# A change to a kernel

A Trainium2 kernel in raw Bass. Each change is traced through the code before it is run; then its result is given, and at the end why.

## The inputs

From the reference program:

~~~python
D_MODEL = 1024
BATCH = 1
SEQ = 512
DEPTH = 2
N_A_LAYERS = DEPTH // 2
N_B_LAYERS = DEPTH - N_A_LAYERS
NORM_EPS = 1e-6
RWKV_HEAD = 64
RWKV_HEADS = D_MODEL // RWKV_HEAD
DECAY_LORA = max(32, int(round(1.8 * (D_MODEL ** 0.5) / 32)) * 32)
AAA_LORA = max(32, int(round(1.8 * (D_MODEL ** 0.5) / 32)) * 32)
GATE_LORA = max(32, int(round(0.6 * (D_MODEL ** 0.8) / 32)) * 32)
GN_EPS = RWKV_HEAD * 1e-5
N_SHIFT_MIX = 6
DIL_PATTERNS = ((128, 1), (512, 4), (2048, 16))
N_DIL_GROUPS = len(DIL_PATTERNS)
DIL_HEADS = 8
DIL_HEAD_DIM = 64
Q_WIDTH = N_DIL_GROUPS * DIL_HEADS * DIL_HEAD_DIM
ATTN_OUT_WIDTH = DIL_HEADS * DIL_HEAD_DIM
N_EXPERT_GROUPS = 4
EXPERTS_PER_GROUP = 4
N_EXPERTS = N_EXPERT_GROUPS * EXPERTS_PER_GROUP
TOP_K_INNER = 2
EXPERT_HIDDEN = D_MODEL // 2
kernel_name = "yoco_rwkv7_dilated_hmoe"
~~~

The reference program's inputs, by name, type and shape:

~~~text
x: float32 [1, 512, 1024]
norm_mix_g: float32 [2, 1024]
norm_ffn_g: float32 [2, 1024]
rwkv_mu: float32 [1, 6, 1024]
rwkv_w_r: float32 [1, 1024, 1024]
rwkv_w_k: float32 [1, 1024, 1024]
rwkv_w_v: float32 [1, 1024, 1024]
rwkv_w0: float32 [1, 1024]
rwkv_w1: float32 [1, 1024, 64]
rwkv_w2: float32 [1, 64, 1024]
rwkv_a0: float32 [1, 1024]
rwkv_a1: float32 [1, 1024, 64]
rwkv_a2: float32 [1, 64, 1024]
rwkv_g1: float32 [1, 1024, 160]
rwkv_g2: float32 [1, 160, 1024]
rwkv_k_k: float32 [1, 1024]
rwkv_k_a: float32 [1, 1024]
rwkv_r_k: float32 [1, 16, 64]
rwkv_ln_w: float32 [1, 1024]
rwkv_ln_b: float32 [1, 1024]
rwkv_w_o: float32 [1, 1024, 1024]
kv_norm_g: float32 [1024]
w_kv: float32 [1024, 3072]
attn_w_q: float32 [1, 1024, 1536]
attn_w_o: float32 [1, 512, 1024]
moe_w_grp: float32 [2, 1024, 4]
moe_b_grp: float32 [2, 4]
moe_w_exp: float32 [2, 1024, 16]
moe_b_exp: float32 [2, 16]
moe_w_gate: float32 [2, 16, 1024, 512]
moe_w_up: float32 [2, 16, 1024, 512]
moe_w_down: float32 [2, 16, 512, 1024]
final_norm_g: float32 [1024]
~~~

## The kernel

This version passes the check below. Parts that the changes do not touch are left out, as marked.

~~~python
import concourse.bass as bass
from concourse import mybir
from contextlib import ExitStack
fp32 = mybir.dt.float32
i32 = mybir.dt.int32
fp32r = mybir.dt.float32r
ALU = mybir.AluOpType
ACT = mybir.ActivationFunctionType
AX = mybir.AxisListType
P = 128
T = 512
D = 1024
J = T // P
KT = D // P
HD = 64
H = D // HD
LORA = 64
GLORA = 160
C = 64
NC = T // C
SLAB = 4096
# ... lines 22 to 24 left out
MU, W0, A0, KK_, KA_, RK_, GMIX, GFFN, GKV = 0, 48, 56, 64, 72, 80, 88, 104, 120
class Chain:
    def __init__(self, eng, sem):
        self.eng, self.sem, self.base, self.n = eng, sem, 0, 0
# ... lines 29 to 38 left out
        self.before, self.per = self.base + self.n, per
# ... lines 40 to 52 left out
    def sb(self, name, shape, dt=fp32):
        return self.enter_context(self.nc.sbuf_tensor(self.stage + name, shape, dt))
    def ps(self, name, shape, dt=fp32):
        return self.enter_context(self.nc.psum_tensor(self.stage + name, shape, dt))
    def sem(self, name):
        self.sems.append(self.nc.alloc_semaphore(self.stage + name))
        return self.sems[-1]
def rwkv_project(nc, io, g, rw):
    with Scope(nc, "project") as s:
# ... lines 62 to 64 left out
        ring = [s.sb(f"ring{i}", [P, SLAB]) for i in range(2)]
        lh = s.sb("lora_hidden", [P, 2, T])
        parrow = s.sb("parrow", [P, P])
        ss = s.sb("ss", [P, J])
# ... lines 69 to 72 left out
        xhat = k[:, :, :].rearrange("p a b -> p (a b)").rearrange("p (j d) -> p j d", j=J)
# ... lines 74 to 83 left out
        bank = g["bank"]
        x_in, par_in, lora_g, lora_wa = map(s.sem, ["x_in", "par_in", "lora_g", "lora_wa"])
        slab_in = [s.sem(f"slab_in{i}") for i in range(2)]
        sumsq, rms, rstd_ok, xhat_ok = map(s.sem, ["sumsq", "rms", "rstd_ok", "xhat_ok"])
        par_tr, par_ok, tr, ev_t, xx_ok, zero_ok = map(s.sem, ["par_tr", "par_ok", "tr", "ev_t", "xx_ok", "zero_ok"])
        mixed, unit, ev_act, ev_dve, g_stored, v_stored = map(s.sem, ["mixed", "unit", "ev_act", "ev_dve", "g_stored", "v_stored"])
        order = [("g", 5), ("v", 3), ("w", 1), ("a", 4), ("k", 2), ("r", 0)]
# ... lines 91 to 96 left out
        def evacuated(eng, u):
            eng.wait_ge(ev_act if allk[u] == "A" else ev_dve, allk[:u + 1].count(allk[u]))
        block = s.enter_context(nc.Block())
        @block.sync
        def _(sp):
            sp.dma_start(xtok, io["x"].rearrange("b (j p) d -> p (b j) d", p=P)).then_inc(x_in, 16)
            rows = [(MU, io["rwkv_mu"].rearrange("a m (k c) -> (a m k) c", c=P)), (W0, io["rwkv_w0"].rearrange("a (k c) -> (a k) c", c=P)),
# ... lines 104 to 140 left out
        def _(pe):
# ... lines 142 to 144 left out
            for kt in range(KT):
                if kt == KT - 1:
                    pe.wait_ge(par_ok, 1)
                for j in range(J):
                    last = nc.tensor.transpose(bank[kt][:, P * j:P * j + P], xhat[:, j, P * kt:P * kt + P], g["ident"][:, :])
                last.then_inc(tr, 1)
            seen = set()
            def begin(u):
# ... lines 153 to 157 left out
            for i, (name, mu) in enumerate(order):
# ... lines 159 to 164 left out
                if name == "g":
                    pe.wait_ge(lora_g, 48)
                    for m, (lo, n) in enumerate([(0, P), (P, GLORA - P)]):
                        b = begin(u)
                        for kt in range(KT):
                            mix(kt)
                            last = nc.tensor.matmul(b[0:n, :], g1[:, kt, lo:lo + n], x[:, kt, :], start=kt == 0, stop=kt == KT - 1)
# ... lines 172 to 182 left out
                elif name == "v":
                    for j in range(J):
                        for half in range(2):
# ... lines 186 to 189 left out
                            for kt in range(KT):
                                mix(kt)
                                last = nc.tensor.matmul(b[:, :], x[:, kt, P * j:P * j + P], wv[:, kt, :], start=kt == 0, stop=kt == KT - 1)
                            last.then_inc(unit, 1)
                            u += 1
                elif name in "wa":
# ... lines 196 to 199 left out
                    for kt in range(KT):
                        mix(kt)
                        last = nc.tensor.matmul(b[0:LORA, :], l1[:, kt, :], x[:, kt, :], start=kt == 0, stop=kt == KT - 1)
# ... lines 203 to 210 left out
                else:
                    for m in range(KT):
# ... lines 213 to 217 left out
                        for kt in range(KT):
                            mix(kt)
                            last = nc.tensor.matmul(b[:, :], wm[:, kt, P * (m % 4):P * (m % 4) + P], x[:, kt, :], start=kt == 0, stop=kt == KT - 1)
# ... lines 221 to 276 left out
            nc.vector.tensor_copy(g["par"][:, :], bank[7][:, 0:P]).then_inc(par_ok, 1)
# ... lines 278 to 286 left out
                nc.vector.tensor_scalar(xT[:, kt, 1:T + 1], bank[kt][:, :], g["par"][:, GMIX + kt:GMIX + kt + 1], None, ALU.mult).then_inc(ev_t, 1)
# ... lines 288 to 301 left out
                    nc.vector.scalar_tensor_tensor(out=xm[i % 2][:, kt, :], in0=xx[:, kt, :], scalar=g["par"][:, MU + KT * mu + kt:MU + KT * mu + kt + 1],
                                                   in1=xT[:, kt, 1:T + 1], op0=ALU.mult, op1=ALU.add).then_inc(mixed, 1)
# ... lines 304 to 306 left out
def rwkv_operands(nc, io, g, rw):
    with Scope(nc, "operands") as s:
# ... lines 309 to 312 left out
        bank = g["bank"]
        small, n_ok, sq_ok, sum_ok, root_ok, cs_ok, ex_ok = map(s.sem, ["small", "n_ok", "sq_ok", "sum_ok", "root_ok", "cs_ok", "ex_ok"])
        rcp, nn_ok, rate_ok, k_ok, rk_ok, bonus_mm, order, exp_ok = map(s.sem, ["rcp", "nn_ok", "rate_ok", "k_ok", "rk_ok", "bonus_mm", "dve_order", "exp_ok"])
        block = s.enter_context(nc.Block())
        @block.vector
        def _(dve):
            ch = Chain(dve, order)
            par = g["par"]
# ... lines 321 to 350 left out
            for m in range(KT):
                dve.wait_ge(nn_ok, m + 1)
                last = nc.vector.scalar_tensor_tensor(out=a[:, m, :], in0=n[:, m, :], scalar=-1.0, in1=a[:, m, :], op0=ALU.mult, op1=ALU.mult)
# ... lines 354 to 373 left out
        def _(pe):
# ... lines 375 to 379 left out
            for m in range(KT):
                pe.wait_ge(rk_ok, m + 1)
                for j in range(J):
                    last = nc.tensor.matmul(bank[0][:, H * j + 2 * m:H * j + 2 * m + 2], tmp[:, m, j:T:J], hsel[:, m, :], start=True, stop=True)
            last.then_inc(bonus_mm, 1)
def rwkv_chunks(nc, io, g, rw):
    PAIRS, GP = H // 2, 4
    with Scope(nc, "chunks") as s:
# ... lines 388 to 394 left out
        be = s.sb("be", [P, PAIRS, 2, C])
# ... lines 396 to 400 left out
        bank = g["bank"]
        names = ["ar_ok", "bk_ok", "bks_ok", "lh_ok", "mm_done", "n_done", "t_done", "tm_ok", "me_ok", "ne_ok", "te_ok", "q_ok", "nq_done", "nt_done", "td_ok", "nd_ok",
                 "nq_ev", "nt_ev", "o1_done", "z_ev", "yp_ev", "fe_done", "fe_ev_d", "fe_ev_a", "o2_done", "so_ev", "dec_ok", "v_in", "y_st"]
        sem = {x: s.sem(x) for x in names}
        setup, zeroed, turn = s.sem("setup"), s.sem("zeroed"), s.sem("turn")
        heads = lambda b: slice(b, H, 2)
        half = lambda b: slice(C * b, C * b + C)
# ... lines 408 to 419 left out
        def _(sp):
            for x in ["v_in", "y_st"]:
                sp.sem_inc(sem[x], 1)
            with sp.Fori(0, NC) as c:
                wait = waiter(sp, c)
                wait("o2_done", 2, 0)
                src = io["v_dram"][bass.ds(c * C, C), :]
# ... lines 427 to 432 left out
        def _(pool):
# ... lines 434 to 439 left out
            with pool.Fori(0, NC) as c:
# ... lines 441 to 444 left out
                at = bass.ds(c * C, C)
# ... lines 446 to 473 left out
        def _(act):
# ... lines 475 to 477 left out
            with act.Fori(0, NC) as c:
                wait = waiter(act, c)
                for b in range(2):
                    wait("t_done", 2, b + 1)
                    src = bank[6 + b][:, :].rearrange("p (m r k) -> p m r k", m=GP, r=2)
# ... lines 483 to 491 left out
                for lv in range(5):
                    for gr in range(2):
                        wait("nt_done", 10, 2 * lv + gr + 1)
                        src = bank[4 + gr][:, 0:GP * C].rearrange("p (h t) -> p h t", h=GP)
# ... lines 496 to 506 left out
        def _(dve):
# ... lines 508 to 513 left out
            with dve.Fori(0, NC) as c:
# ... lines 515 to 523 left out
                for lv in range(6):
                    for gr in range(2):
                        wait("nq_done", 12, 2 * lv + gr + 1)
                        b = bank[6 + gr][:, :].rearrange("p (h x t) -> p h x t", h=GP, x=2)
                        at = pairs(gr)
# ... lines 529 to 563 left out
        def _(pe):
# ... lines 565 to 570 left out
            with pe.Fori(0, NC) as c:
# ... lines 572 to 582 left out
                for q in QUARTERS:
                    for place in range(GP * q, GP * q + GP):
                        h, par = head(place)
# ... lines 586 to 590 left out
                for place in range(H):
                    h, par = head(place)
# ... lines 593 to 641 left out
def rwkv_finish(nc, io, g, rw):
    h = g["h"]
    with Scope(nc, "finish") as s:
        big = lambda x: rw[x][:, :, :].rearrange("p a b -> p (a b)").rearrange("p (j d) -> p j d", j=J)
        y, v, gate, sq, zT = big("r"), big("k"), big("w"), big("a"), rw["n"]
        ring = [rw[x][:, :, :] for x in ["e1", "e2"]]
# ... lines 648 to 650 left out
        bank = g["bank"]
        y_in, vg_in, h_in, wo_in, order, mu_ok, cent_ok, sq_ok, var_ok, root_ok = map(
            s.sem, ["y_in", "vg_in", "h_in", "wo_in", "order", "mu_ok", "cent_ok", "sq_ok", "var_ok", "root_ok"])
        rstd_ok, normed, z_ok, tr, ev_a, ev_d, o_done, h_ok, pool_order, ln_in = map(
            s.sem, ["rstd_ok", "normed", "z_ok", "tr", "ev_a", "ev_d", "o_done", "h_ok", "pool_order", "ln_in"])
# ... lines 656 to 670 left out
        def _(dve):
# ... lines 672 to 682 left out
            for j in range(J):
# ... lines 684 to 686 left out
                nc.vector.reciprocal(var[:, j, :], var[:, j, :]).then_inc(rstd_ok, 1)
# ... lines 688 to 692 left out
            for kt in range(1, KT, 2):
                dve.wait_ge(tr, kt + 1)
                nc.vector.tensor_copy(zT[:, kt, :], bank[kt][:, :]).then_inc(ev_d, 1)
            dve.wait_ge(h_in, 16)
            for u in range(2 * J):
                dve.wait_ge(o_done, u + 1)
                hh = h[:, u // 2, 512 * (u % 2):512 * (u % 2) + 512]
                nc.vector.tensor_tensor(hh, bank[u][:, :], hh, ALU.add).then_inc(h_ok, 1)
        @block.gpsimd
        def _(pool):
            ch = Chain(pool, pool_order)
            pool.wait_ge(ln_in, 32)
            for j in range(J):
                pool.wait_ge(rstd_ok, j + 1)
# ... lines 707 to 710 left out
        def _(act):
            for j in range(J):
                act.wait_ge(cent_ok, j + 1)
                nc.scalar.activation(sq[:, j, :], y[:, j, :], ACT.Square).then_inc(sq_ok, 1)
            for j in range(J):
                act.wait_ge(var_ok, j + 1)
                nc.scalar.activation(var[:, j, :], var[:, j, :], ACT.Sqrt, scale=1.0 / HD, bias=g["eps"][:, 1:2]).then_inc(root_ok, 1)
            for kt in range(0, KT, 2):
                act.wait_ge(tr, kt + 1)
                nc.scalar.activation(zT[:, kt, :], bank[kt][:, :], ACT.Copy).then_inc(ev_a, 1)
        @block.tensor
        def _(pe):
            pe.wait_ge(z_ok, J)
            for kt in range(KT):
                for j in range(J):
                    last = nc.tensor.transpose(bank[kt][:, P * j:P * j + P], y[:, j, P * kt:P * kt + P], g["ident"][:, :])
                last.then_inc(tr, 1)
            pe.wait_ge(ev_a, KT // 2)
            pe.wait_ge(ev_d, KT // 2)
            pe.wait_ge(wo_in, 32)
            for u in range(2 * J):
                for kt in range(KT):
                    last = nc.tensor.matmul(bank[u][:, :], zT[:, kt, P * (u // 2):P * (u // 2) + P], ring[u % 2][:, kt, :], start=kt == 0, stop=kt == KT - 1)
                last.then_inc(o_done, 1)
def moe(nc, io, g, layer):
    h, bank = g["h"], g["bank"]
    NE, NG, EG = 16, 4, 4
    FH = D // 2
    SPLITS = 4
    PIECE = 2048
    with Scope(nc, f"moe{layer}") as s:
# ... lines 742 to 744 left out
        raw = [s.sb(f"raw{i}", [P, PIECE]) for i in range(6)]
        whi = [s.sb(f"whi{i}", [P, PIECE], fp32r) for i in range(SPLITS)]
        wlo = [s.sb(f"wlo{i}", [P, PIECE], fp32r) for i in range(SPLITS)]
        xg = s.sb("xg", [P, D])
        xhi = [s.sb(f"xhi{i}", [P, KT, P], fp32r) for i in range(2)]
        xlo = [s.sb(f"xlo{i}", [P, KT, P], fp32r) for i in range(2)]
# ... lines 751 to 757 left out
        ss, rstd = s.sb("ss", [P, J]), s.sb("rstd", [P, J])
# ... lines 759 to 774 left out
        par_in, sumsq, rms, rstd_ok, xhat_ok, xn_ok, xn_st, tr, ev_a, ev_d, lg_done, order = map(
            s.sem, ["par_in", "sumsq", "rms", "rstd_ok", "xhat_ok", "xn_ok", "xn_st", "tr", "ev_a", "ev_d", "lg_done", "order"])
        gs_ok, eg_ok, d_ok, e2_ok, ms_ok, rank_done, pos_ok, tok_zero, tok_st, tok_in, tok_tr, idx_ok, zero_ok = map(
            s.sem, ["gs_ok", "eg_ok", "d_ok", "e2_ok", "ms_ok", "rank_done", "pos_ok", "tok_zero", "tok_st", "tok_in", "tok_tr", "idx_ok", "zero_ok"])
        comb_in = [s.sem(f"comb_in{i}") for i in range(J)]
        comb_ok, turn = s.sem("comb_ok"), s.sem("turn")
        def loop_sems(tag):
            r = {x: s.sem(tag + x) for x in ["hi_ok", "split_ok", "piece_used", "xt_done", "xh_ok", "xl_ok", "sg_ok", "hid_ok", "ht_done", "hh_ok", "hl_ok",
# ... lines 783 to 790 left out
        def start(eng, m, names):
            for x in names:
                eng.sem_inc(m[x], {"split_ok": 6, "piece_used": m["lead"]}.get(x, 1))
# ... lines 794 to 799 left out
        def split_hi(act, m, n, slot, uses):
            act.wait_ge(m["raw_in"][slot % 6], uses * 16)
            act.wait_ge(m["piece_used"], n + 1)
            nc.scalar.activation(whi[slot % SPLITS][:, :], raw[slot % 6][:, :], ACT.Copy).then_inc(m["hi_ok"], 1)
        def split_lo(dve, m, n, slot):
            dve.wait_ge(m["hi_ok"], n + 2)
            nc.vector.tensor_tensor(wlo[slot % SPLITS][:, :], raw[slot % 6][:, :], whi[slot % SPLITS][:, :].bitcast(fp32), ALU.subtract).then_inc(m["split_ok"], 1)
        def product(pe, m, n, slot, b, hi, lo, k0, begin, end):
# ... lines 808 to 813 left out
            ins.then_inc(m["piece_used"], 1)
        def pe_tokens(pe, m, c):
            pe.wait_ge(m["xg_in"], c * 16 + 16)
            pe.wait_ge(m["xl_ok"], c * 2 + 1)
# ... lines 818 to 826 left out
        def pe_gate(pe, m, c, x, half, n, slot):
            if half == 0:
                pe.wait_ge(m["xl_ok"], c * 2 + 3)
# ... lines 830 to 840 left out
        def act_tokens(act, m, c, x):
            act.wait_ge(m["xt_done"], c + 2)
            for b in range(2):
                nc.scalar.activation(xhi[x][:, 4 * b:4 * b + 4, :], bank[b][:, :].rearrange("p (k t) -> p k t", k=4), ACT.Copy).then_inc(m["xh_ok"], 1)
        def dve_tokens(dve, m, c, x):
            for b in range(2):
                dve.wait_ge(m["xh_ok"], c * 2 + b + 2)
                nc.vector.tensor_tensor(xlo[x][:, 4 * b:4 * b + 4, :], bank[b][:, :].rearrange("p (k t) -> p k t", k=4),
                                        xhi[x][:, 4 * b:4 * b + 4, :].bitcast(fp32), ALU.subtract).then_inc(m["xl_ok"], 1)
        def act_gate(act, m, c, n):
            act.wait_ge(m["piece_used"], n + m["lead"] + 1)
            act.wait_ge(m["hid_ok"], c + 1)
            nc.scalar.activation(sg[:, :], bank[2][:, :], ACT.Silu).then_inc(m["sg_ok"], 1)
        def dve_up(dve, m, c, n):
            dve.wait_ge(m["piece_used"], n + m["lead"] + 1)
# ... lines 856 to 858 left out
        def act_hidden(act, m, c):
            act.wait_ge(m["ht_done"], c + 2)
            nc.scalar.activation(hhi[:, :, :], bank[4][:, :].rearrange("p (k t) -> p k t", k=4), ACT.Copy).then_inc(m["hh_ok"], 1)
        def dve_hidden(dve, m, c):
            dve.wait_ge(m["hh_ok"], c + 2)
            nc.vector.tensor_tensor(hlo[:, :, :], bank[4][:, :].rearrange("p (k t) -> p k t", k=4), hhi[:, :, :].bitcast(fp32),
                                    ALU.subtract).then_inc(m["hl_ok"], 1)
        def act_output(act, m, c, half, n):
            act.wait_ge(m["piece_used"], n + m["lead"] + 1)
            if half == 0:
                act.wait_ge(m["y_st"], c * 16 + 1)
            nc.scalar.activation(yo[:, 512 * half:512 * half + 512], bank[5 + half][:, :], ACT.Copy).then_inc(m["y_ok"], 1)
# ... lines 871 to 919 left out
        def _(pool):
# ... lines 921 to 946 left out
            def outputs(rows):
                for j in range(J):
                    for k in range(2):
                        dst = (xn if k == 0 else xnT2)[:, j, :]
                        pool.indirect_dma_start(dst, None, rows, bass.IndirectOffsetOnAxis(ap=pos[:, k, j:j + 1], axis=0)).then_inc(comb_in[j], 16)
# ... lines 952 to 958 left out
        def _(act):
            start(act, main, ["hi_ok", "xh_ok", "sg_ok", "hh_ok", "y_ok", "y_st"])
            for j in range(J):
                nc.scalar.activation(yo[:, :], h[:, j, :], ACT.Square, accum_out=ss[:, j:j + 1]).then_inc(sumsq, 1)
                act.wait_ge(sumsq, j + 1)
            nc.scalar.activation(ss[:, :], ss[:, :], ACT.Sqrt, scale=1.0 / D, bias=g["eps"][:, 0:1]).then_inc(rms, 1)
            act.wait_ge(xn_ok, J)
            act.dma_start(xn_dram.rearrange("(p j) d -> p j d", j=J), xn[:, :, :]).then_inc(xn_st, 16)
            for kt in range(0, KT, 2):
                act.wait_ge(tr, kt + 1)
                nc.scalar.activation(xnT[:, kt, :], bank[kt][:, :], ACT.Copy).then_inc(ev_a, 1)
            act.wait_ge(gs_ok, 1)
            nc.scalar.activation(v16[0][:, :, :], v16[0][:, :, :], ACT.Exp).then_inc(eg_ok, 1)
            act.wait_ge(d_ok, 1)
# ... lines 973 to 977 left out
            def round_(e, x):
                first, last = (isinstance(e, int) and e == v for v in (0, NE - 1))
# ... lines 980 to 1015 left out
        def _(dve):
            start(dve, main, ["split_ok", "xl_ok", "hid_ok", "hl_ok"])
            dve.wait_ge(rms, 1)
            nc.vector.reciprocal(rstd[:, :], ss[:, :]).then_inc(rstd_ok, 1)
            dve.wait_ge(rstd_ok, 1)
# ... lines 1021 to 1023 left out
            for kt in range(1, KT, 2):
                dve.wait_ge(tr, kt + 1)
                nc.vector.tensor_copy(xnT[:, kt, :], bank[kt][:, :]).then_inc(ev_d, 1)
# ... lines 1027 to 1038 left out
            V.tensor_tensor(v16[0][:, :, :], gl, over(gm), ALU.subtract).then_inc(gs_ok, 1)
# ... lines 1040 to 1054 left out
            V.tensor_tensor(dd[:, :], m2[:, :], m1[:, :], ALU.subtract).then_inc(d_ok, 1)
# ... lines 1056 to 1090 left out
            def round_(e, x):
                first, last = (isinstance(e, int) and e == v for v in (0, NE - 1))
                todo = ([] if first else [piece(e, x, k) for k in (4, 5)]) + [piece(e + 1, 1 - x, k) for k in range(2 if last else 4)]
                lo = lambda: split_lo(dve, main, *todo.pop(0)[:2])
# ... lines 1095 to 1099 left out
                if not last:
# ... lines 1101 to 1107 left out
            with overflow(dve):
                start(dve, more, ["split_ok", "xl_ok", "hid_ok", "hl_ok"])
                def further_round(e, b, c):
                    dve_tokens(dve, more, c, 0)
                    for k in range(6):
                        split_lo(dve, more, c * 6 + k, k)
# ... lines 1114 to 1116 left out
            for j in range(J):
                dve.wait_ge(comb_in[j], 32)
                for k in range(2):
                    src = (xn if k == 0 else xnT2)[:, j, :]
                    V.scalar_tensor_tensor(out=h[:, j, :], in0=src, scalar=wgt[:, k, j:j + 1], in1=h[:, j, :], op0=ALU.mult, op1=ALU.add).then_inc(comb_ok, 1)
                    dve.wait_ge(comb_ok, 2 * j + k + 1)
        @block.tensor
        def _(pe):
            start(pe, main, ["piece_used", "xt_done", "ht_done"])
            pe.wait_ge(xn_ok, J)
            for kt in range(KT):
                for j in range(J):
                    last = nc.tensor.transpose(bank[kt][:, P * j:P * j + P], xn[:, j, P * kt:P * kt + P], g["ident"][:, :])
                last.then_inc(tr, 1)
            pe.wait_ge(ev_a, KT // 2)
            pe.wait_ge(ev_d, KT // 2)
            pe.wait_ge(par_in, 80)
            for j in range(J):
                for kt in range(KT):
                    last = nc.tensor.matmul(bank[0][:, (NG + NE) * j:(NG + NE) * (j + 1)], xnT[:, kt, P * j:P * j + P], wr[:, kt, :], start=kt == 0, stop=kt == KT - 1)
            last.then_inc(lg_done, 1)
# ... lines 1138 to 1144 left out
            def round_(e, x):
                first, last = (isinstance(e, int) and e == v for v in (0, NE - 1))
                k = iter(range(6))
                at = lambda: piece(e, x, next(k))[:2]
                pe_gate(pe, main, e, x, 0, *at())
                if not first:
                    pe_hidden(pe, main, e - 1)
                pe_gate(pe, main, e, x, 1, *at())
                if not first:
                    for half in range(2):
                        pe_down(pe, main, e - 1, half, *at())
                if not last:
                    pe_tokens(pe, main, e + 1)
                for half in range(2):
                    pe_up(pe, main, e, x, half, *at())
# ... lines 1160 to 1163 left out
            with overflow(pe):
                start(pe, more, ["piece_used", "xt_done", "ht_done"])
                pe.wait_ge(main["y_ok"], 2 * NE + 1)
                def further_round(e, b, c):
                    pe_tokens(pe, more, c)
                    for k, part in enumerate([pe_gate, pe_up]):
# ... lines 1170 to 1173 left out
                        pe_down(pe, more, c, half, c * 6 + (4 + half), 4 + half)
                each_further(pe, further_round)
def attention(nc, io, g):
    h, bank = g["h"], g["bank"]
    G, AH = 3, 8
    W = AH * HD
    SCALE = HD ** -0.5
# ... lines 1181 to 1195 stand in the diff
        negm = s.sb("negm", [P, G, J, AH])
# ... lines 1197 to 1212 stand in the diff
        def projected(u):
            gi, kind, i = u // 12, u % 12 // 4, u % 4
# ... lines 1215 to 1230 stand in the diff
            ch.inc(nc.gpsimd.memset(mask[0][:, :, :], 0.0))
            ch.inc(nc.gpsimd.memset(mask[1][:, :], 0.0))
            ch.inc(nc.gpsimd.memset(mask[2][:, :], 1.0))
            ch.link(nc.gpsimd.memset(residue[:, :], 0.0))
            def keep(m, op, fill, base, pattern, per_partition):
                ch.link(nc.gpsimd.affine_select(out=m, in_=m, compare_op=op, fill=fill, base=base, pattern=pattern, channel_multiplier=per_partition))
            m0 = mask[0][:, :, :].rearrange("p j (i k) -> p j i k", i=J)
            window = P
            keep(m0, ALU.is_ge, FAR, 0, [[1, J], [-1, J], [-J, P]], J)
            keep(m0, ALU.is_ge, FAR, window, [[-1, J], [1, J], [J, P]], -J)
            keep(mask[1][:, :], ALU.is_ge, FAR, 0, [[-1, P]], 1)
            keep(mask[2][:, :], ALU.is_ge, 0.0, 0, [[-1, P]], 1)
            r4 = residue[:, :].rearrange("p (a b) -> p a b", b=4)
            nc.gpsimd.affine_select(out=r4, in_=r4, compare_op=ALU.not_equal, fill=1.0, base=0, pattern=[[0, P // 4], [-1, 4]],
                                    channel_multiplier=1).then_inc(mask_ok, 1)
# ... lines 1246 to 1261 stand in the diff
                    act.wait_ge(o_done, u - 1)
                nc.scalar.activation(pT[u % 2], bank[3 + u % 2][:, :], ACT.Copy).then_inc(pt_ok, 1)
            for u, (gi, hh, js) in enumerate(units):
                act.wait_ge(max_ok, u + 1)
                if u >= 2:
                    act.wait_ge(t_done, u - 1)
                n = T // len(js)
                for i, j in enumerate(js):
                    ins = nc.scalar.activation(pr[u % 2][:, n * i:n * i + n], sm[u % 2][:, n * i:n * i + n], ACT.Exp,
                                               bias=negm[:, gi, j, hh:hh + 1], accum_out=lsum[:, gi, j, hh:hh + 1])
# ... lines 1272 to 1283 stand in the diff
            dve.wait_ge(rms, 1)
            V.reciprocal(rstd[:, :], ss[:, :]).then_inc(rstd_ok, 1)
# ... lines 1286 to 1297 stand in the diff
            ch.link(V.tensor_scalar(mask[2][:, :], mask[2][:, :], 1.0, -FAR, ALU.subtract, ALU.mult))
            def output(u):
                gi, hh, js = units[u]
                dve.wait_ge(o_done, u + 1)
                src = bank[5 + u % 2][:, 0:HD * len(js)].rearrange("p (j v) -> p j v", j=len(js))
                V.tensor_copy(oacc[gi][:, js[0]:js[0] + len(js), HD * hh:HD * hh + HD], src).then_inc(o_ev, 1)
            dve.wait_ge(ev_a, NPROJ // 2)
            for u, (gi, hh, js) in enumerate(units):
# ... lines 1306 to 1308 left out
                if gi == 0:
                    V.scalar_tensor_tensor(out=sm[u % 2], in0=bank[u % 3][:, :], scalar=SCALE, in1=mask[0][:, js[0], :], op0=ALU.mult, op1=ALU.add).then_inc(sm_ok, 1)
                    dve.wait_ge(sm_ok, u + 1)
                    V.tensor_reduce(out=negm[:, gi, js[0], hh:hh + 1], in_=sm[u % 2], axis=AX.X, op=ALU.max, negate=True).then_inc(max_ok, 1)
                else:
                    v3 = lambda x: x.rearrange("p (j t) -> p j t", j=J)
                    V.scalar_tensor_tensor(out=v3(sm[u % 2]), in0=v3(bank[u % 3][:, :]), scalar=SCALE,
                                           in1=mask[gi][:, :].rearrange("p (x t) -> p x t", x=1).to_broadcast([P, J, P]), op0=ALU.mult, op1=ALU.add).then_inc(sm_ok, 1)
                    dve.wait_ge(sm_ok, u + 1)
# ... lines 1318 to 1323 stand in the diff
            dve.wait_ge(max_ok, NU)
            ch.link(V.tensor_tensor(least[:, :, :], negm[:, 0, :, :], negm[:, 1, :, :], ALU.min))
            ch.link(V.tensor_tensor(least[:, :, :], least[:, :, :], negm[:, 2, :, :], ALU.min))
            for gi in range(G):
                ins = V.tensor_tensor(negm[:, gi, :, :], negm[:, gi, :, :], least[:, :, :], ALU.subtract)
                if gi < G - 1:
                    ch.inc(ins)
                else:
                    ch.wait()
                    ins.then_inc(d_ok, 1)
            dve.wait_ge(e_ok, 1)
            for gi in range(G):
                ch.link(V.tensor_tensor(lsum[:, gi, :, :], lsum[:, gi, :, :], negm[:, gi, :, :], ALU.mult))
# ... lines 1337 to 1339 left out
            for gi in range(G):
                ch.link(V.tensor_tensor(negm[:, gi, :, :], negm[:, gi, :, :], den[:, :, :], ALU.mult))
            dve.wait_ge(o_ev, NU)
            heads = lambda t, j: t[:, j, :].rearrange("p (h v) -> p h v", h=AH)
            for j in range(J):
                for gi in range(G):
                    ch.link(V.tensor_tensor(heads(oacc[gi], j), heads(oacc[gi], j),
# ... lines 1347 to 1358 stand in the diff
            pe.wait_ge(xhat_ok, J)
            for kt in range(KT):
# ... lines 1361 to 1381 stand in the diff
            nc.tensor.matmul(bank[7][:, 0:P], residue[:, :], residue[:, :], start=True, stop=True).then_inc(res_mm, 1)
            def scores(u):
                gi, hh, js = units[u]
                rows = slice(HD * (hh % 2), HD * (hh % 2) + HD)
                if u >= 3:
                    pe.wait_ge(sm_ok, u - 2)
                for i, j in enumerate(js):
                    q = qT[gi][rows, hh // 2, P * j:P * j + P]
                    out, k = (bank[u % 3][:, :], kT[gi][rows, hh // 2, :]) if gi == 0 else (bank[u % 3][:, P * i:P * i + P], kT[gi][rows, hh // 2, P * j:P * j + P])
                    ins = nc.tensor.matmul(out, q, k, start=True, stop=True)
                ins.then_inc(s_done, 1)
            def values(u):
                gi, hh, js = units[u]
# ... lines 1395 to 1397 left out
                for i in range(J):
                    out = bank[5 + u % 2][:, 0:HD] if gi == 0 else bank[5 + u % 2][:, HD * i:HD * i + HD]
                    ins = nc.tensor.matmul(out, pT[u % 2][:, P * i:P * i + P], vv[gi][:, i, HD * hh:HD * hh + HD],
                                           start=gi > 0 or i == 0, stop=gi > 0 or i == J - 1)
# ... lines 1402 to 1404 left out
            for u in range(NU):
# ... lines 1406 to 1410 left out
                for i in range(J):
                    ins = nc.tensor.transpose(bank[3 + u % 2][:, P * i:P * i + P], pr[u % 2][:, P * i:P * i + P], g["ident"][:, :])
                ins.then_inc(t_done, 1)
                if u >= 1:
                    values(u - 1)
            values(NU - 1)
            pe.wait_ge(comb_ok, J)
            for b in range(W // P):
# ... lines 1419 to 1432 stand in the diff
    with Scope(nc, "final") as s:
        gb = s.sb("gb", [P, D])
        junk = s.sb("junk", [P, D])
        ss, rstd = s.sb("ss", [P, J]), s.sb("rstd", [P, J])
        g_in, sumsq, rms, rstd_ok, done, stored = map(s.sem, ["g_in", "sumsq", "rms", "rstd_ok", "done", "stored"])
        block = s.enter_context(nc.Block())
# ... lines 1439 to 1446 left out
        def _(act):
            for j in range(J):
                nc.scalar.activation(junk[:, :], h[:, j, :], ACT.Square, accum_out=ss[:, j:j + 1]).then_inc(sumsq, 1)
                act.wait_ge(sumsq, j + 1)
            nc.scalar.activation(ss[:, :], ss[:, :], ACT.Sqrt, scale=1.0 / D, bias=g["eps"][:, 0:1]).then_inc(rms, 1)
        @block.vector
        def _(dve):
            dve.wait_ge(rms, 1)
            nc.vector.reciprocal(rstd[:, :], ss[:, :]).then_inc(rstd_ok, 1)
            dve.wait_ge(rstd_ok, 1)
# ... lines 1457 to 1460 left out
def build(nc, io, out):
    top = Scope(nc, "all")
    with top:
        g = {
            "ident": top.sb("ident", [P, P]), "par": top.sb("par", [P, P]), "eps": top.sb("eps", [P, 2]),
            "blockones": top.sb("blockones", [P, P]), "chmask": top.sb("chmask", [P, P]), "upper": top.sb("upper", [P, P]), "ones": top.sb("ones", [P, P]), "h": top.sb("h", [P, J, D]),
            "ident2": top.sb("ident2", [P, C]), "down4": top.sb("down4", [P, 4]), "base16": top.sb("base16", [P, 16]), "tokid": top.sb("tokid", [P, J]), "ints": top.sb("ints", [P, 16], i32), "lowmask": top.sb("lowmask", [C, C]), "bonus": top.sb("bonus", [P, J, H]),
            "bank": [top.ps(f"bank{i}", [P, 512]) for i in range(8)],
            "ready": top.sem("constants_ready"),
        }
        io["g_dram"] = nc.dram_tensor("g_dram", [T, D], fp32).ap()
        for i in range(2):
            io[f"xn_dram{i}"] = nc.dram_tensor(f"xn_dram{i}", [T, D], fp32).ap()
            io[f"tok_dram{i}"] = nc.dram_tensor(f"tok_dram{i}", [16 * T, 1], fp32).ap()
            io[f"out_dram{i}"] = nc.dram_tensor(f"out_dram{i}", [16 * T, D], fp32).ap()
        io["y_dram"] = nc.dram_tensor("y_dram", [T, D], fp32).ap()
        io["v_dram"] = nc.dram_tensor("v_dram", [T, D], fp32).ap()
        with nc.Block() as block:
            @block.gpsimd
            def _(pool):
# ... lines 1481 to 1496 left out
                for rows, base in ((P, C), (C, 0)):
                    for x in range(2):
                        keep(g["chmask"][0:rows, C * x:C * x + C], 0.0, ALU.is_ge, base - 1 + x, 1, -1)
# ... lines 1500 to 1503 left out
        with Scope(nc, "rwkv") as s:
            rw = {n: s.sb("rw_" + n, [P, KT, T]) for n in "rkwa"}
            rwkv_project(nc, io, g, rw)
            for x in ["n", "e1", "e2", "tmp"]:
                rw[x] = s.sb("rw_" + x, [P, KT, T])
# ... lines 1509 to 1539 left out
    arrays, io = {}, {}
# ... lines 1541 to 1543 left out
        io[name] = nc.dram_tensor(f"in_{name}_dram", a.shape, _mybir.dt.from_np(a.dtype), kind="ExternalInput").ap()
# ... lines 1545 to 1548 left out
~~~

## The check

Each version is built for the chip and then run in the instruction-level simulator with its race detector on. The run must end, and the outputs must be finite and agree with the reference within bounds. A version can fail by a data race, a semaphore race, a deadlock, NaN or inf, wrong values, a read of memory that it has not written, or a refusal by the build. The simulator fills memory that was never written with NaN and refuses most reads of bytes that still belong to an earlier tile.

## Change 1, to the kernel above

~~~diff
--- before.py
+++ after.py
@@ -1181,15 +1181,16 @@
     FAR = -1.0e30
     with Scope(nc, "attn") as s:
         xhat = s.sb("xhat", [P, J, D])
-        xk = s.sb("xk", [P, KT, T])
-        xq = s.sb("xq", [P, KT, T])
-        ring = [s.sb(f"ring{i}", [P, KT, W]) for i in range(3)]
+        whi = [s.sb(f"whi{i}", [P, 4, W], fp32r) for i in range(2)]
+        wlo = [s.sb(f"wlo{i}", [P, 4, W], fp32r) for i in range(2)]
         kT = [s.sb(f"kT{i}", [P, AH // 2, T]) for i in range(G)]
         qT = [s.sb(f"qT{i}", [P, AH // 2, T]) for i in range(G)]
         vv = [s.sb(f"v{i}", [P, J, W]) for i in range(G)]
-        sm, pr, pT = ([xhat[:, n, 512 * i:512 * i + 512] for i in range(2)] for n in range(3))
-        oacc = [xk[:, 0:4, :], xk[:, 4:8, :], xq[:, 0:4, :]]
-        oT = xq[:, 4:8, :]
+        sm, pr = ([xhat[:, n, 512 * i:512 * i + 512] for i in range(2)] for n in range(2))
+        pTb = s.sb("pT", [P, 2, T])
+        pT = [pTb[:, i, :] for i in range(2)]
+        ol = s.sb("ol", [P, W // P, T], fp32r)
+        raw = [xhat[:, 2 * i:2 * i + 2, :].rearrange("p a b -> p (a b)").rearrange("p (k n) -> p k n", k=4) for i in range(2)]
         mask = [s.sb("mask0", [P, J, T]), s.sb("mask1", [P, P]), s.sb("mask2", [P, P])]
         residue = s.sb("residue", [P, P])
         ss, rstd = s.sb("ss", [P, J]), s.sb("rstd", [P, J])
@@ -1197,16 +1198,51 @@
         lsum = s.sb("lsum", [P, G, J, AH])
         least = s.sb("least", [P, J, AH])
         den = s.sb("den", [P, J, AH])
-        sumsq, rms, rstd_ok, xhat_ok, tr, xk_ok, xq_ok, unit, ev_a, ev_d = map(
-            s.sem, ["sumsq", "rms", "rstd_ok", "xhat_ok", "tr", "xk_ok", "xq_ok", "unit", "ev_a", "ev_d"])
+        sumsq, rms, rstd_ok, xhat_ok, tr, xh_ok, xl_ok, unit, ev_a, ev_d = map(
+            s.sem, ["sumsq", "rms", "rstd_ok", "xhat_ok", "tr", "xh_ok", "xl_ok", "unit", "ev_a", "ev_d"])
         pool_order, mask_ok, res_mm, m2_ok, s_done, sm_ok, max_ok, p_ok, t_done, pt_ok, o_done, o_ev = map(
             s.sem, ["pool_order", "mask_ok", "res_mm", "m2_ok", "s_done", "sm_ok", "max_ok", "p_ok", "t_done", "pt_ok", "o_done", "o_ev"])
-        order, d_ok, e_ok, w_ok, comb_ok, otr, ot_a, ot_d, out_done, h_ok = map(
-            s.sem, ["order", "d_ok", "e_ok", "w_ok", "comb_ok", "otr", "ot_a", "ot_d", "out_done", "h_ok"])
-        slab_in = [s.sem(f"slab_in{i}") for i in range(3)]
+        order, d_ok, e_ok, w_ok, comb_ok, otr, out_done, h_ok = map(
+            s.sem, ["order", "d_ok", "e_ok", "w_ok", "comb_ok", "otr", "out_done", "h_ok"])
+        piece_in = [s.sem(f"piece_in{i}") for i in range(2)]
+        hi_ok, lo_ok, piece_used, oh_ok, ol_ok = map(s.sem, ["hi_ok", "lo_ok", "piece_used", "oh_ok", "ol_ok"])
         units = [(0, hh, (j,)) for hh in range(AH) for j in range(J)] + [(gi, hh, tuple(range(J))) for gi in (1, 2) for hh in range(AH)]
         NU = len(units)
         NPROJ = 12 * G
+        pieces = [(gi, kind, kh) for gi in range(G) for kind in range(3) for kh in range(2)]
+        NP = len(pieces)
+        def source(n):
+            if n >= NP:
+                return io["attn_w_o"][0][:, W * (n - NP):W * (n - NP) + W]
+            gi, kind, kh = pieces[n]
+            rows = slice(P * 4 * kh, P * 4 * kh + P * 4)
+            return (io["w_kv"][rows, W * gi:W * gi + W], io["attn_w_q"][0, rows, W * gi:W * gi + W], io["w_kv"][rows, W * (G + gi):W * (G + gi) + W])[kind]
+        def raw_of(n):
+            return vv[1 + n][:, :, :] if n < 2 else raw[n % 2]
+        def gain(n, k):
+            gi, kind, kh = pieces[n]
+            at = (GMIX + KT if kind == 1 else GKV) + 4 * kh + k
+            return g["par"][:, at:at + 1]
+        def split_hi(act, n):
+            act.wait_ge(piece_in[n % 2], 16 * (n // 2 + 1))
+            if n >= 2:
+                if n % 2:
+                    act.wait_ge(unit, 4 * ((n - 3) // 2 + 1))
+                else:
+                    act.wait_ge(piece_used, n // 2)
+            for k in range(4):
+                ins = nc.scalar.activation(whi[n % 2][:, k, :], raw_of(n)[:, k, :], ACT.Copy, scale=gain(n, k) if n < NP else 1.0)
+            ins.then_inc(hi_ok, 1)
+        def split_lo(dve, n):
+            dve.wait_ge(hi_ok, n + 1)
+            for k in range(4):
+                ins = nc.vector.scalar_tensor_tensor(out=wlo[n % 2][:, k, :], in0=raw_of(n)[:, k, :], scalar=gain(n, k) if n < NP else 1.0,
+                                                     in1=whi[n % 2][:, k, :].bitcast(fp32), op0=ALU.mult, op1=ALU.subtract)
+            ins.then_inc(lo_ok, 1)
+        with nc.sbuf_tensor("attn_xhi", [P, KT, T], fp32r) as xhi, nc.sbuf_tensor("attn_xlo", [P, KT, T], fp32r) as xlo:
+            pass
+        oacc = [s.sb(f"oacc{i}", [P, J, W]) for i in range(G)]
+        oh = s.sb("oh", [P, W // P, T], fp32r)
         block = s.enter_context(nc.Block())
         def evacuated(eng, u):
             eng.wait_ge(ev_d if u % 2 else ev_a, u // 2 + 1)
@@ -1215,16 +1251,12 @@
             return (kT, qT, vv)[kind][gi][:, i, :]
         @block.sync
         def _(sp):
-            def load(i, src, k, need):
-                if need:
-                    sp.wait_ge(unit, need)
-                sp.dma_start(ring[i][:, :, :] if k == KT else ring[i][:, :, :].rearrange("p a b -> p (a b)").rearrange("p (a b) -> p a b", a=k),
-                             src.rearrange("(k p) n -> p k n", p=P)).then_inc(slab_in[i], 16)
-            for gi in range(G):
-                for i, src in enumerate([io["w_kv"][:, W * gi:W * gi + W], io["attn_w_q"][0, :, W * gi:W * gi + W],
-                                         io["w_kv"][:, W * (G + gi):W * (G + gi) + W]]):
-                    load(i, src, KT, 12 * (gi - 1) + 4 * (i + 1) if gi else 0)
-            load(0, io["attn_w_o"][0], W // P, 12 * (G - 1) + 4)
+            for n in range(NP + 2):
+                if n in (2, 3):
+                    sp.wait_ge(tr, KT)
+                if n >= 2:
+                    sp.wait_ge(lo_ok, n - 1)
+                sp.dma_start(raw_of(n), source(n).rearrange("(k p) n -> p k n", p=P)).then_inc(piece_in[n % 2], 16)
         @block.gpsimd
         def _(pool):
             ch = Chain(pool, pool_order)
@@ -1246,16 +1278,21 @@
         @block.scalar
         def _(act):
             for j in range(J):
-                nc.scalar.activation(xq[:, 0:2, :].rearrange("p a b -> p (a b)"), h[:, j, :], ACT.Square, accum_out=ss[:, j:j + 1]).then_inc(sumsq, 1)
+                nc.scalar.activation(kT[0][:, 0:2, :].rearrange("p a b -> p (a b)"), h[:, j, :], ACT.Square, accum_out=ss[:, j:j + 1]).then_inc(sumsq, 1)
                 act.wait_ge(sumsq, j + 1)
             nc.scalar.activation(ss[:, :], ss[:, :], ACT.Sqrt, scale=1.0 / D, bias=g["eps"][:, 0:1]).then_inc(rms, 1)
+            split_hi(act, 0)
+            split_hi(act, 1)
             for kt in range(KT):
                 act.wait_ge(tr, kt + 1)
-                act.wait_ge(xk_ok, kt + 1)
-                nc.scalar.activation(xq[:, kt, :], bank[kt][:, :], ACT.Copy, scale=g["par"][:, GMIX + KT + kt:GMIX + KT + kt + 1]).then_inc(xq_ok, 1)
-            for u in range(0, NPROJ, 2):
-                act.wait_ge(unit, u + 1)
-                nc.scalar.activation(projected(u), bank[u % 8][:, :], ACT.Copy).then_inc(ev_a, 1)
+                nc.scalar.activation(xhi[:, kt, :], bank[kt][:, :], ACT.Copy).then_inc(xh_ok, 1)
+            for sl in range(NPROJ // 4):
+                split_hi(act, 2 * sl + 2)
+                for u in (4 * sl, 4 * sl + 2):
+                    act.wait_ge(unit, u + 1)
+                    nc.scalar.activation(projected(u), bank[u % 8][:, :], ACT.Copy).then_inc(ev_a, 1)
+                if sl < NPROJ // 4 - 1:
+                    split_hi(act, 2 * sl + 3)
             def transposed(u):
                 act.wait_ge(t_done, u + 1)
                 if u >= 2:
@@ -1272,12 +1309,14 @@
                 ins.then_inc(p_ok, 1)
                 if u >= 1:
                     transposed(u - 1)
+                if u == 2:
+                    split_hi(act, NP + 1)
             transposed(NU - 1)
             act.wait_ge(d_ok, 1)
             nc.scalar.activation(negm[:, :, :, :], negm[:, :, :, :], ACT.Exp, scale=-1.0).then_inc(e_ok, 1)
-            for b in range(0, 4, 2):
+            for b in range(4):
                 act.wait_ge(otr, b + 1)
-                nc.scalar.activation(oT[:, b, :], bank[b][:, :], ACT.Copy).then_inc(ot_a, 1)
+                nc.scalar.activation(oh[:, b, :], bank[b][:, :], ACT.Copy).then_inc(oh_ok, 1)
         @block.vector
         def _(dve):
             V = nc.vector
@@ -1286,12 +1325,18 @@
             dve.wait_ge(rstd_ok, 1)
             for j in range(J):
                 V.tensor_scalar(xhat[:, j, :], h[:, j, :], rstd[:, j:j + 1], None, ALU.mult).then_inc(xhat_ok, 1)
+            split_lo(dve, 0)
+            split_lo(dve, 1)
             for kt in range(KT):
-                dve.wait_ge(tr, kt + 1)
-                V.tensor_scalar(xk[:, kt, :], bank[kt][:, :], g["par"][:, GKV + kt:GKV + kt + 1], None, ALU.mult).then_inc(xk_ok, 1)
-            for u in range(1, NPROJ, 2):
-                dve.wait_ge(unit, u + 1)
-                V.tensor_copy(projected(u), bank[u % 8][:, :]).then_inc(ev_d, 1)
+                dve.wait_ge(xh_ok, kt + 1)
+                V.tensor_tensor(xlo[:, kt, :], bank[kt][:, :], xhi[:, kt, :].bitcast(fp32), ALU.subtract).then_inc(xl_ok, 1)
+            for sl in range(NPROJ // 4):
+                split_lo(dve, 2 * sl + 2)
+                for u in (4 * sl + 1, 4 * sl + 3):
+                    dve.wait_ge(unit, u + 1)
+                    V.tensor_copy(projected(u), bank[u % 8][:, :]).then_inc(ev_d, 1)
+                if sl < NPROJ // 4 - 1:
+                    split_lo(dve, 2 * sl + 3)
             ch = Chain(dve, order)
             dve.wait_ge(res_mm, 1)
             ch.link(V.tensor_tensor(mask[2][:, :], bank[7][:, 0:P], mask[2][:, :], ALU.mult))
@@ -1318,6 +1363,8 @@
                     V.tensor_reduce(out=negm[:, gi, :, hh], in_=v3(sm[u % 2]), axis=AX.X, op=ALU.max, negate=True).then_inc(max_ok, 1)
                 if u >= 2:
                     output(u - 2)
+                if u == 2:
+                    split_lo(dve, NP + 1)
             output(NU - 2)
             output(NU - 1)
             dve.wait_ge(p_ok, NU)
@@ -1347,12 +1394,12 @@
                                             negm[:, gi, j, :].rearrange("p (h x) -> p h x", x=1).to_broadcast([P, AH, HD]), ALU.mult))
                 ch.link(V.tensor_tensor(oacc[0][:, j, :], oacc[0][:, j, :], oacc[1][:, j, :], ALU.add))
                 V.tensor_tensor(oacc[0][:, j, :], oacc[0][:, j, :], oacc[2][:, j, :], ALU.add).then_inc(comb_ok, 1)
-            for b in range(1, 4, 2):
-                dve.wait_ge(otr, b + 1)
-                V.tensor_copy(oT[:, b, :], bank[b][:, :]).then_inc(ot_d, 1)
+            for b in range(4):
+                dve.wait_ge(oh_ok, b + 1)
+                V.tensor_tensor(ol[:, b, :], bank[b][:, :], oh[:, b, :].bitcast(fp32), ALU.subtract).then_inc(ol_ok, 1)
             for u in range(2 * J):
                 dve.wait_ge(out_done, u + 1)
-                hh = h[:, u // 2, 512 * (u % 2):512 * (u % 2) + 512]
+                hh = h[:, u % J, 512 * (u // J):512 * (u // J) + 512]
                 V.tensor_tensor(hh, bank[u][:, :], hh, ALU.add).then_inc(h_ok, 1)
         @block.tensor
         def _(pe):
@@ -1361,21 +1408,28 @@
                 for j in range(J):
                     last = nc.tensor.transpose(bank[kt][:, P * j:P * j + P], xhat[:, j, P * kt:P * kt + P], g["ident"][:, :])
                 last.then_inc(tr, 1)
-            for u in range(NPROJ):
-                gi, kind, i = u // 12, u % 12 // 4, u % 4
-                b = bank[u % 8]
-                if u >= 8:
-                    evacuated(pe, u - 8)
-                else:
-                    pe.wait_ge(xq_ok, KT)
-                if i == 0:
-                    pe.wait_ge(slab_in[kind], 16 * (gi + 1))
-                x = xq if kind == 1 else xk
-                for kt in range(KT):
-                    w = ring[kind][:, kt, :]
-                    a, c = (x[:, kt, P * i:P * i + P], w) if kind == 2 else (w[:, P * i:P * i + P], x[:, kt, :])
-                    last = nc.tensor.matmul(b[:, :], a, c, start=kt == 0, stop=kt == KT - 1)
-                last.then_inc(unit, 1)
+            def three_passes(out, a, b, begin, end):
+                nc.tensor.matmul(out, a[0], b[0], start=begin, stop=False)
+                nc.tensor.matmul(out, a[0], b[1], start=False, stop=False)
+                return nc.tensor.matmul(out, a[1], b[0], start=False, stop=end)
+            for n, (gi, kind, kh) in enumerate(pieces):
+                pe.wait_ge(lo_ok, n + 1)
+                for i in range(4):
+                    u = n // 2 * 4 + i
+                    if kh == 0:
+                        if u >= 8:
+                            evacuated(pe, u - 8)
+                        elif u == 0:
+                            pe.wait_ge(xl_ok, KT)
+                    for k in range(4):
+                        x = [v[:, 4 * kh + k, P * i:P * i + P] if kind == 2 else v[:, 4 * kh + k, :] for v in (xhi, xlo)]
+                        w = [v[n % 2][:, k, :] if kind == 2 else v[n % 2][:, k, P * i:P * i + P] for v in (whi, wlo)]
+                        a, c = (x, w) if kind == 2 else (w, x)
+                        last = three_passes(bank[u % 8][:, :], a, c, kh == 0 and k == 0, kh == 1 and k == 3)
+                    if kh == 1:
+                        last.then_inc(unit, 1)
+                    elif i == 3:
+                        last.then_inc(piece_used, 1)
             pe.wait_ge(mask_ok, 1)
             pe.wait_ge(ev_a, NPROJ // 2)
             pe.wait_ge(ev_d, NPROJ // 2)
@@ -1419,14 +1473,13 @@
                 for j in range(J):
                     ins = nc.tensor.transpose(bank[b][:, P * j:P * j + P], oacc[0][:, j, P * b:P * b + P], g["ident"][:, :])
                 ins.then_inc(otr, 1)
-            pe.wait_ge(ot_a, 2)
-            pe.wait_ge(ot_d, 2)
-            pe.wait_ge(slab_in[0], 16 * (G + 1))
-            wo = ring[0][:, :, :].rearrange("p a b -> p (a b)").rearrange("p (a b) -> p a b", a=W // P)
+            pe.wait_ge(oh_ok, W // P)
+            pe.wait_ge(ol_ok, W // P)
+            pe.wait_ge(lo_ok, NP + 2)
             for u in range(2 * J):
+                half, j = u // J, u % J
                 for kt in range(W // P):
-                    ins = nc.tensor.matmul(bank[u][:, :], oT[:, kt, P * (u // 2):P * (u // 2) + P], wo[:, kt, 512 * (u % 2):512 * (u % 2) + 512],
-                                           start=kt == 0, stop=kt == W // P - 1)
+                    ins = three_passes(bank[u][:, :], [v[:, kt, P * j:P * j + P] for v in (oh, ol)], [v[half][:, kt, :] for v in (whi, wlo)], kt == 0, kt == W // P - 1)
                 ins.then_inc(out_done, 1)
 def final_norm(nc, io, g, out):
     h = g["h"]
~~~

### Trace

1. Hunks in order.
- Buffers: `xk`, `xq`, `ring` go. `whi`, `wlo` (two each, [P,4,512] fp32r), `pTb`, `ol` and the `raw` views of `xhat` come.
- Semaphores and helpers: `piece_in`, `hi_ok`, `lo_ok`, `piece_used`, `oh_ok`, `ol_ok`; `source`, `raw_of`, `gain`, `split_hi`, `split_lo`. `xhi`/`xlo` are taken and given back, then `oacc` and `oh` are taken.
- sync: 20 piece loads.
- scalar: junk now goes to `kT[0]`; splits, `xhi` and four `oh` copies are added.
- vector: splits, `xlo`, `ol`, new `h` indices.
- tensor: projections in 18 half-K pieces of three passes; output product with `half, j`.

2. Space. Removed: 16+16+48 = 80 KiB. Added: `whi`/`wlo` 32, `pTb` 4, `ol` 8, and `xhi`/`xlo` 32, the last reused by `oacc` 24 + `oh` 8. That is 76 KiB, so the scope shrinks by 4 KiB.

3. Does the reused region clash? `xhi` covers the first 16 KiB and `xlo` the second, if the allocator hands the freed range out again in order. Then `oacc[0..1]` lies on `xhi`, and `oacc[2]` and `oh` on `xlo`. The last read of `xhi`/`xlo` is PE piece 17. The first `oacc` write is in `output(0)` after `dve.wait_ge(o_done, 1)`, a PE increment issued after all projections; matmuls complete in program order by the Trainium skill's "TensorE: Matmul & The Clock Gate". `oh` is written after `otr`, later still. Every byte of `oacc` and `oh` is written before its read. Whether a handle may be used after its `with` has closed is not printed. The address is presumably fixed at entry; this remains a small risk.

4. Loads. n=0 and 1 go to `vv[1]`, `vv[2]`, which nothing else touches until units 20 and 32. n=2 waits `tr >= 8` and `lo_ok >= 1`; n=3 waits `lo_ok >= 2`. The `tr` wait covers transposes still reading `xhat`. n=4 writes `raw[0]` after `lo_ok >= 3`, so `split_lo(2)` has read it, and that one waited `hi_ok >= 3`, so ACT has read it too. n=18 waits 17 and n=19 waits 18. Can two loads share `piece_in[0]` in flight? Load 2 needs `lo_ok >= 1`, which needs piece 0 landed at 16; likewise later. Piece 18 expects 16*10 = 160, and n=0,2,...,18 are ten loads.

5. Overwriting `whi[n % 2]`. Even n waits `piece_used >= n//2`: n=2 waits 1 (piece 0 used), n=18 waits 9; PE increments once for each kh=0 piece, 0..16, nine times. Odd n waits `unit >= 4*((n-3)//2+1)`: n=3 waits 4, the four units ended by piece 1; n=19 waits 36, all units. `wlo` is covered since `split_lo` waits `hi_ok >= n+1` behind the same wait. Hi and lo order is 0,1,2,...,18,19 on both engines, so the counts name the right piece.

6. Does the projection deadlock? At sl=0 ACT runs `split_hi(2)`: load 2 needs `tr` and `lo_ok` 1, both reached, and piece 0 needs `xl_ok >= 8`, supplied by the `xlo` loop before DVE enters its sl loop. ACT then takes units 0 and 2, which piece 1 finishes with `lo_ok >= 2`. `split_hi(3)` needs `unit >= 4`, which needs no evacuation. At sl=4, piece 8 covers units 16..19 and waits for evacuation of 8..11, done at sl=2. At sl=8, `split_hi(18)` needs piece 16 done, evacuating 24..27, done at sl=6. No cycle.

7. PSUM. Units 4q..4q+3 occupy four separate banks. Piece 2q starts each at k=0 and piece 2q+1 ends each at k=3, so four groups are open but in four banks. The first pass alone carries `start`, and the other two add. Reuse at u>=8 is checked in the kh=0 half by `evacuated(pe, u - 8)`. Bank 0 before unit 0: transposed x is read by ACT, then DVE after `xh_ok`, and PE waits `xl_ok >= 8`, covering all eight banks.

8. Values. The norm gains moved onto the weight rows. Row 128*(4kh+k)+p takes `par[p, at]` with `at` using 4kh+k, equal to the old kt. Kind 1 uses GMIX+KT, others GKV, as the old `xq` and `xk`. `wlo` = raw*gain - whi, matching `ALU.mult, ALU.subtract`. `xhi` is indexed 4*kh+k. Operand order for kind 2 is x stationary, w moving; otherwise w stationary, giving q and k transposed. The dropped lo*lo term is small. All matmul operands are fp32r on both sides, written by ACT or DVE as fp32r.

9. Junk in `kT[0][:, 0:2, :]` is 1024 floats, as wide as an `h` row. The first real writes come at units 0 and 1, after PE waited on splits ordered behind `rms`. Closed by `act.wait_ge(sumsq, j + 1)`.

10. Attention phase. `sm` and `pr` lie in `xhat[:, 0:2]`, which is `raw[0]`. Piece 18 was read there by ACT and by DVE's `split_lo(18)` before DVE writes `sm`; DVE then passes `ch.link` waits, and ACT writes `pr` only after `max_ok`. Piece 19 lives in `xhat[:, 2:4]`, where `pT` used to be; `pT` is now its own buffer. No overlap with a late landing load.

11. Could `split_lo(NP + 1)` at u=2 lock? DVE has already raised `max_ok` to 3 and waits `o_done >= 1`, then `hi_ok >= 20`. ACT at u=2 needs `max_ok >= 3`, `t_done >= 1`, then `t_done >= 2` for `transposed(1)`. PE reaches that with `p_ok` 2 and `sm_ok` counts already supplied on the printed lines of `scores` (scores(4) needs 2). PE's prefetch distance is left out, but `sm_ok` is at 3 by then, enough even for scores(5). ACT then runs `split_hi(19)`, needing unit 36 and load 19, both independent.

12. Output. ACT copies bank b to `oh` after `otr`, DVE subtracts after `oh_ok >= b+1`: the two never read one bank together. PE waits both at 4 and `lo_ok >= 20`, exactly NP+2. For u = 4*half+j PE uses tokens of j and columns of `whi[half]`; piece 18 is columns 0:512 and piece 19 the rest. DVE adds into `h[:, u % J, 512*(u // J)...]`, the same mapping. Banks 4..7 were last read before `comb_ok`.

13. Weighing. No fault is found in the counts, banks, indices or space. The riskiest access is `xhi`/`xlo` used after release under `oacc`/`oh`; it is closed on the hardware side by `dve.wait_ge(o_done, u + 1)`, with only the builder's treatment of a released handle unseen. Forecast: the version passes.

Verdict before the run: it passes the check (chance of passing: 86 in 100).

### Result

The version passed the check.

## Why change 1 passed

A near version failed with a semaphore race:

~~~text
SemaphoreRace: SP (I-4111) increments semaphore 131:attn_piece_in0 from 16 to 32 and is not ordered after Activation (I-4182)'s wait for it >= 16, which can be met by SP (I-4108) (incremented it to 16) and also by this update: on hardware the wait may pass after either.
~~~

From that version to this one:

~~~diff
--- before.py
+++ after.py
@@ -1255,5 +1255,5 @@
                 if n in (2, 3):
                     sp.wait_ge(tr, KT)
-                if n >= 4:
+                if n >= 2:
                     sp.wait_ge(lo_ok, n - 1)
                 sp.dma_start(raw_of(n), source(n).rearrange("(k p) n -> p k n", p=P)).then_inc(piece_in[n % 2], 16)
~~~

The likeliest break was `piece_in[0]`, shared by loads 0, 2, 4 and so on. The message names `attn_piece_in0`, raised from 16 to 32 with no order after Activation's wait for 16.

With `if n >= 4:`, load 2 waited only for `tr` at `KT`. Those transposes follow `xhat_ok` and `rms`, and the scalar engine issues `rms` before `split_hi(act, 0)`. So `tr` says nothing about whether `act.wait_ge(piece_in[n % 2], ...)` has passed.

With `if n >= 2:`, load 2 first waits `lo_ok >= 1`. That increment comes from `split_lo(dve, 0)`, behind `hi_ok >= 1`, which the scalar engine raises only after its wait for 16. For every later n, `lo_ok >= n - 1` gives the same chain from piece n-2, and load 3 gets it through `lo_ok >= 2`.

The rule, that an increment which the wait did not count must be ordered after that wait or after the increments that it counted, fits the message. The Trainium skill's "DMA: Bandwidth & Descriptors" gives the chip's reason: two DMAs in flight on one semaphore can fill a count before the earlier data has all landed. Wrong data in the near version on a chip was not run.

The trace in hindsight. The forecast was right. Step 4 decided it: "Load 2 needs `lo_ok >= 1`, which needs piece 0 landed at 16" asks the very question the near version failed. It names the landing, and an order after the increments that ACT's wait counts is enough.

Step 8 is false in part: "All matmul operands are fp32r on both sides" holds for the three-pass products; `scores` multiplies `qT` and `kT`, declared as plain fp32.

These counts recount correctly: 76 against 80 KiB, ten even loads to 160, nine `piece_used` increments, `unit` 36. Step 3's guess about using `xhi` and `xlo` after their `with` closes is settled for build and simulator. Step 11 rested partly on left-out PE lines; the run completed.

To carry over. When a load loop alternates a few completion semaphores, check for each load from the first reuse on that its issue waits for something raised after the consumer's wait on the previous load of that semaphore, or after the increments which that wait counts. A wait that only frees the destination buffer, like `tr` here, need not do so.
